# A change to a kernel

A Trainium2 kernel in raw Bass. Each change is traced through the code before it is run; then its result is given, and at the end why.

## The inputs

From the reference program:

~~~python
D_MODEL = 2048
BATCH = 1
SEQ = 512
DEPTH = 2
CHUNK = 64
Q_BLOCK = 2 * CHUNK
N_A = (DEPTH + 1) // 2
N_B = DEPTH - N_A
D_RNN = 5 * D_MODEL // 4
LRU_BLOCKS = 10
LRU_BW = D_RNN // LRU_BLOCKS
CONV_W = 4
LRU_C = 8.0
N_HEADS = 16
HEAD_DIM = 128
D_ATTN = N_HEADS * HEAD_DIM
EPS = 1e-6
kernel_name = "hawk_stickbreak_yoco_trunk"
_drawn_inputs = setup_inputs
def setup_inputs(seed: int = 0) -> dict:
    key = jax.random.key(seed)
    ks = jax.random.split(key, 20)
    def nrm(k, shape, scale):
        return jax.random.normal(k, shape, jnp.float32) * scale
    x = nrm(ks[0], (BATCH, SEQ, D_MODEL), 1.0)
    a_norm = 1.0 + nrm(ks[1], (N_A, D_MODEL), 0.01)
    a_w_in = nrm(ks[2], (N_A, D_MODEL, 2 * D_RNN), D_MODEL ** -0.5)
    a_conv_w = nrm(ks[3], (N_A, CONV_W, D_RNN), CONV_W ** -0.5)
    a_conv_b = nrm(ks[4], (N_A, D_RNN), 0.01)
    a_w_r = nrm(ks[5], (N_A, LRU_BLOCKS, LRU_BW, LRU_BW), LRU_BW ** -0.5)
    a_b_r = nrm(ks[6], (N_A, D_RNN), 0.01)
    a_w_i = nrm(ks[7], (N_A, LRU_BLOCKS, LRU_BW, LRU_BW), LRU_BW ** -0.5)
    a_b_i = nrm(ks[8], (N_A, D_RNN), 0.01)
    u = jax.random.uniform(ks[9], (N_A, D_RNN), jnp.float32, minval=0.9, maxval=0.999)
    a_root = u ** (1.0 / LRU_C)
    a_lambda = jnp.log(a_root) - jnp.log1p(-a_root)
    a_w_out = nrm(ks[10], (N_A, D_RNN, D_MODEL), D_RNN ** -0.5)
    kv_norm = 1.0 + nrm(ks[11], (D_MODEL,), 0.01)
    w_kv = nrm(ks[12], (D_MODEL, 2 * D_ATTN), D_MODEL ** -0.5)
    b_norm = 1.0 + nrm(ks[13], (N_B, D_MODEL), 0.01)
    b_w_in = nrm(ks[14], (N_B, D_MODEL, 2 * D_ATTN), D_MODEL ** -0.5)
    b_w_out = nrm(ks[15], (N_B, D_ATTN, D_MODEL), D_ATTN ** -0.5)
    final_norm = 1.0 + nrm(ks[16], (D_MODEL,), 0.01)
    return {
        "x": x, "a_norm": a_norm, "a_w_in": a_w_in, "a_conv_w": a_conv_w,
        "a_conv_b": a_conv_b, "a_w_r": a_w_r, "a_b_r": a_b_r, "a_w_i": a_w_i,
        "a_b_i": a_b_i, "a_lambda": a_lambda, "a_w_out": a_w_out,
        "kv_norm": kv_norm, "w_kv": w_kv, "b_norm": b_norm, "b_w_in": b_w_in,
        "b_w_out": b_w_out, "final_norm": final_norm,
    }
def setup_inputs(seed=0):
    import zlib
    import numpy as np
    out = dict(_drawn_inputs(seed))
    spreads = {}
    factors = {'a_norm': 8.0,
     'a_b_r': 8.0,
     'a_b_i': 8.0,
     'kv_norm': 8.0,
     'b_norm': 8.0,
     'final_norm': 5.808}
    for name, (base, spread) in spreads.items():
        noise = np.random.default_rng([zlib.crc32(name.encode()), seed]).standard_normal(out[name].shape)
        drawn = base * np.exp(spread * noise) if base else spread * noise
        out[name] = __import__('jax').numpy.asarray(drawn.astype(out[name].dtype))
    for name, factor in factors.items():
        out[name] = (out[name] * factor).astype(out[name].dtype)
    return out
~~~

## The kernel

This version passes the check below. Parts that the changes do not touch are left out, as marked.

~~~python
from contextlib import ExitStack
import concourse.bass as bass
from concourse import mybir
F32 = mybir.dt.float32
F32R = mybir.dt.float32r
ACT = mybir.ActivationFunctionType
ALU = mybir.AluOpType
AX = mybir.AxisListType
P = 128
S = 512
D = 2048
R = 2560
KD = D // P
KR = R // P
TT = S // P
HEADS = 16
PAIRS = HEADS // 2
BLOCKS = 10
EPS = 1e-6
LRU_C = 8.0
SCALE = float(P) ** -0.5
RING = 4
# ... lines 23 to 34 stand in the diff
GAIN_ROWS, A_ROWS, B_ROWS = (C_GA, KD), (0, C_BI), (C_BI, C_GA - C_BI)
X_CHUNKS = (0, 2, 4, 8, 12, 16)
FULL_GROUPS, U_HALF, U_LAST = 3, 48, 56
Z_AT = {3: (4, 0), 2: (5, 0), 0: (5, 384), 1: (6, 0)}
WT_AT = {0: (4, 0), 1: (5, 0), 3: (5, 384), 2: (6, 0)}
W_OFF = {0: 0, 1: 128, 2: 384, 3: 768}
K_OFF = {0: 0, 1: 129, 2: 386, 3: 771}
WT_OFF = {0: 0, 1: 512, 3: 896, 2: 1024}
# ... lines 43 to 48 stand in the diff
    with ExitStack() as ctx:
        def sb(name, shape, dt=F32, scope=ctx):
            return scope.enter_context(nc.sbuf_tensor(name, shape, dt))
        def gap(name, size, scope=ctx):
            sb(name, [P, size // 4], F32, scope)
        def sem(name):
            return ctx.enter_context(nc.semaphore(name))
        ident = sb("ident", [P, P])
        ones = sb("ones", [P, P])
        cT = sb("cT", [P, NC])
# ... lines 59 to 63 left out
        rs_tok = sb("rs_tok", [P, TT])
# ... lines 65 to 67 left out
        rb = sb("rb", [P, S])
        stage = sb("stage", [P, RING, 512])
        w_hi = sb("w_hi", [P, RING, 512], F32R)
        w_lo = sb("w_lo", [P, RING, 512], F32R)
        x_hi = sb("x_hi", [P, KD, S], F32R)
        x_lo = sb("x_lo", [P, KD, S], F32R)
        with ExitStack() as mem12:
            y_hi = sb("y_hi", [P, KR, S], F32R, mem12)
            y_lo = sb("y_lo", [P, KR, S], F32R, mem12)
# ... lines 77 to 81 left out
            with ExitStack() as mem1:
# ... lines 83 to 85 left out
                gate = sb("gate", [P, 2, S], F32, mem1)
                rbuf = sb("rbuf", [P, 2, S], F32, mem1)
                tbuf = sb("tbuf", [P, 2, S], F32, mem1)
                abuf = sb("abuf", [P, 2, S], F32, mem1)
                xbp = sb("xbp", [P, 2, S + 4], F32, mem1)
            with ExitStack() as mem2:
# ... lines 92 to 97 stand in the diff
            x1_f = sb("x1_f", [P, 4, S], F32, mem34)
            with ExitStack() as mem3:
                q_hi = sb("q_hi", [P, 2, S], F32R, mem3)
                q_lo = sb("q_lo", [P, 2, S], F32R, mem3)
                k_hi = sb("k_hi", [P, 2, S], F32R, mem3)
                k_lo = sb("k_lo", [P, 2, S], F32R, mem3)
                v_hi = sb("v_hi", [P, TT, 2 * P], F32R, mem3)
                v_lo = sb("v_lo", [P, TT, 2 * P], F32R, mem3)
                sg = sb("sg", [P, 2, S], F32, mem3)
                kf = sb("kf", [P, 2, S], F32, mem3)
# ... lines 108 to 118 left out
        ps = [ctx.enter_context(nc.psum_tensor(f"ps{b}", [P, S], F32)) for b in range(8)]
# ... lines 120 to 124 left out
        hi_ready = sem("hi_ready")
        lo_ready = sem("lo_ready")
        w_used = sem("w_used")
# ... lines 128 to 141 left out
        rb_ready = sem("rb_ready")
# ... lines 143 to 164 left out
        x1_lo_ready = sem("x1_lo_ready")
        acc_step = sem("acc_step")
        stat_ready = sem("stat_ready")
        g_taken = sem("g_taken")
        g_sig = sem("g_sig")
        sg_ready = sem("sg_ready")
# ... lines 171 to 176 stand in the diff
        sig_ready = sem("sig_ready")
        stick_ready = sem("stick_ready")
        wgt_masked = sem("wgt_masked")
        wgt_ready = sem("wgt_ready")
        wt_turned = sem("wt_turned")
        wt_hi_ready = sem("wt_hi_ready")
        wt_lo_ready = sem("wt_lo_ready")
        pv_done = sem("pv_done")
        o_f = sem("o_f")
        o_hi_ready = sem("o_hi_ready")
        o_lo_ready = sem("o_lo_ready")
# ... lines 188 to 192 left out
        rs_ready = sem("rs_ready")
        scaled_a = sem("scaled_a")
        scaled_b = sem("scaled_b")
        stored = sem("stored")
        def f(ap):
            return ap.bitcast(F32)
# ... lines 199 to 212 stand in the diff
            def load(src, j, first, u):
                if not first:
                    sp.wait_ge(lo_ready, u - RING + 1)
                dst = stage[:, j % RING, :]
                if src.shape[0] == 2 * P:
                    dst = dst.rearrange("p (k c) -> p k c", k=2)
                    src = src.rearrange("(k p) c -> p k c", p=P)
                sp.dma_start(dst, src).then_inc(stage_full[j % RING], 16)
            def at(col, width=256):
                return bass.ds(col if isinstance(col, int) else sp.snap(col), width)
            def src1(n, j):
                j = j % 18
                if j >= 16:
                    w = a_w_r if j == 16 else a_w_i
# ... lines 227 to 233 stand in the diff
                sp.dma_start(dst[first:first + src.shape[0], :], src).then_inc(signal, 16)
            def load_x(c):
                a, b = P * X_CHUNKS[c], P * X_CHUNKS[c + 1]
                sp.dma_start(xraw[:, :, a:b], x_v[:, :, a:b]).then_inc(x_in[c], 16)
# ... lines 238 to 253 left out
            for j in range(RING, N1):
                load(src1(j // 18, j), j, False, U1 + j)
            with sp.Fori(1, B1) as it:
                for j in range(N1):
                    load(src1(it * 2 + j // 18, j), j, False, it * N1 + (U1 + j))
            with sp.Fori(0, B2) as it:
                for j in range(N2):
# ... lines 261 to 269 stand in the diff
                    src = b_w_out[0, P * k:P * k + P, 512 * c:512 * c + 512]
                else:
                    k, c = 2 * (j % 8), 6 + (j - U_HALF) // 8
                    src = b_w_out[0, P * k:P * k + 2 * P, 256 * c:256 * c + 256]
                load(src, j, False, U4 + j)
                if j == 14:
                    sp.wait_ge(o_lo_ready, 1 + HEADS)
                    g_row = final_norm.rearrange("(a n) -> a n", a=1)
                    sp.dma_start(g_fin[:, :], g_row.to_broadcast([P, D])).then_inc(g_fin_in, 16)
            o_v = out.rearrange("b (t p) n -> (b t) p n", p=P)
            for t in range(TT):
                for half, scaled in ((1, scaled_b), (0, scaled_a)):
                    sp.wait_ge(scaled, t + 1)
                    c = D // 2 * half
                    sp.dma_start(o_v[t, :, c:c + D // 2], x2[:, t, c:c + D // 2]).then_inc(stored, 16)
            sp.wait_ge(stored, 16 * 2 * TT)
        @block.tensor
        def _(pe):
            def product(dst, a_hi, a_lo, b_hi, b_lo, start, stop, check=True):
                for n, (a, b) in enumerate(((a_hi, b_hi), (a_hi, b_lo), (a_lo, b_hi))):
                    mm = pe.matmul(dst, a, b, start=start and n == 0, stop=stop and n == 2,
                                   skip_group_check=not check)
                return mm
            def unit_t(j, u, bank, m_hi, m_lo, k0, k_end):
                pe.wait_ge(lo_ready, u + 1)
                s = j % RING
                for kk in range(2):
                    for m in range(2):
                        c = 256 * kk + P * m
                        mm = product(ps[bank + m][:, :], w_hi[:, s, c:c + P], w_lo[:, s, c:c + P],
                                     m_hi[:, k0 + kk, :], m_lo[:, k0 + kk, :],
                                     k0 + kk == 0, k0 + kk == k_end - 1)
                mm.then_inc(w_used, 1)
# ... lines 303 to 315 left out
            def spread(nth):
                pe.wait_ge(diag_ready, nth)
                pe.matmul(ps[4][:, :], ones[:, :], diag[:, :, :].rearrange("p t n -> p (t n)"),
                          start=True, stop=True).then_inc(rs_spread, 1)
            def unit1(it, j):
                u = it * N1 + (U1 + j)
                b, jj = j // 18, j % 18
# ... lines 323 to 345 left out
            with pe.Fori(0, B1 - 1) as it:
                for j in range(TURN, N1 + TURN):
                    unit1(it, j)
            for j in range(TURN, N1):
                unit1(B1 - 1, j)
            with pe.Fori(0, B2) as it:
                for j in range(N2):
# ... lines 353 to 377 stand in the diff
                    mm = product(ps[bank][:, c:c + n], q_hi[:, h, P * i:P * i + P], q_lo[:, h, P * i:P * i + P],
# ... lines 379 to 386 stand in the diff
                        mm = pe.transpose(ps[bank][:, c + P * (i - k):c + P * (i - k) + P],
# ... lines 388 to 434 stand in the diff
                                   is_transpose=True, start=m == 0, stop=False, skip_group_check=True)
                return mm
            def unit4(j):
                if j < U_HALF:
                    k, c, heads, n = j % KD, j // KD, 1, 4
                else:
                    k, c, heads, n = 2 * (j % 8), FULL_GROUPS, 2, 2
                if c == 0:
                    pe.wait_ge(o_lo_ready, 1 + k + 1)
                if k == 0:
                    pe.wait_ge(x1_f_ready, 4 * c + n)
                pe.wait_ge(lo_ready, U4 + j + 1)
                s, w = j % RING, 512 // heads
                for kk in range(heads):
# ... lines 449 to 455 stand in the diff
                        mm = product(ps[4 * (c % 2) + t][:, 0:w], o_hi[:, k + kk, P * t:P * t + P],
                                     o_lo[:, k + kk, P * t:P * t + P], w_hi[:, s, w * kk:w * kk + w],
                                     w_lo[:, s, w * kk:w * kk + w], False, k + kk == KD - 1, check=False)
                mm.then_inc(w_used, 1)
            def last_columns():
                pe.wait_ge(x1_f_ready, KD)
                for t in range(TT):
                    add_x1(ps[t], t, KD - 2, 2)
                    for j in range(8):
                        if t == 0:
                            pe.wait_ge(lo_ready, U4 + U_LAST + j + 1)
                        hi_w, lo_w = (last_hi, last_lo) if j < 4 else (w_hi, w_lo)
                        for kk in range(2):
                            k, c = 2 * j + kk, 256 * kk
                            mm = product(ps[t][:, 0:256], o_hi[:, k, P * t:P * t + P], o_lo[:, k, P * t:P * t + P],
# ... lines 471 to 477 stand in the diff
        @block.scalar
        def _(act):
            def split_hi(phase, j, slot):
# ... lines 481 to 486 stand in the diff
                nc.scalar.activation(w_hi[:, slot, 256:512], stage[:, slot, 256:512], ACT.Identity,
                                     scale=cT[:, col + 1:col + 2]).then_inc(hi_ready, 1)
            def hi(phase, j, u):
                act.wait_ge(stage_full[u % RING], 16 * (u // RING + 1))
                if u >= RING:
                    act.wait_ge(w_used, u - RING + 1)
                split_hi(phase, j, u % RING)
            def hi_at(phase, n, base, it, last, q):
                ph, j, off = ahead(phase, n, last, q)
                slot = off % RING
                first = base + off - slot
                act.wait_ge(stage_full[slot], it * (4 * n) + (4 * first + 16))
                act.wait_ge(w_used, it * n + (base + off - RING + 1))
                split_hi(ph, j, slot)
            def x_parts(a, b):
                for k in range(a, b):
                    act.wait_ge(x_turned, k + 1)
                    nc.scalar.copy(x_hi[:, k, :], ps[4 + k % 4][:, :]).then_inc(x_hi_ready, 1)
# ... lines 505 to 524 left out
            def work1(it, pos):
# ... lines 526 to 535 left out
                if pos in range(18, 26) or pos in range(36, 44):
# ... lines 537 to 548 left out
                    if rel == 1:
# ... lines 550 to 553 left out
                        for m in range(2):
                            nc.scalar.activation(abuf[:, m, :], rbuf[:, m, :], ACT.Exp,
                                                 scale=c_neg[:, bass.ds(t0 + m, 1)]).then_inc(a_ready, 1)
# ... lines 557 to 575 left out
            def work2(it, pos):
                for b in range(2):
                    if pos == 10 * b + 11:
                        for m in range(2):
                            act.wait_ge(res_step, it * 8 + (4 * b + m + 3))
                            act.wait_ge(acc_step, it * 4 + (2 * b + m + 1))
# ... lines 582 to 584 left out
            def body2(it, last):
                for q in range(N2):
                    hi_at(2, N2, U2, it, last, q)
                    work2(it, q + LOOK)
                    if last and q + LOOK == 26:
                        act.wait_ge(sqrt_in, 2)
                        nc.scalar.activation(small[:, 1, :], small[:, 1, :], ACT.Sqrt).then_inc(sqrt_out, 1)
# ... lines 592 to 644 stand in the diff
            def square(bank, w, t, c, nth):
                act.wait_ge(x2_taken, nth)
                nc.scalar.activation(bank[:, 0:w], bank[:, 0:w], ACT.Square,
                                     accum_out=ss5[:, t, c:c + 1]).then_inc(x2_sq, 1)
            def squares(c):
                for t in range(TT):
                    square(ps[4 * (c % 2) + t], 512 if c < FULL_GROUPS else 256, t, c, TT * c + t + 1)
            for u in range(AHEAD, N4):
                act.wait_ge(stage_full[u % RING], 16 * ((U4 + u) // RING + 1))
                if u < U_LAST:
                    act.wait_ge(w_used, U4 + u - RING + 1)
                    split_hi(4, u, u % RING)
                elif u < U_LAST + 4:
                    nc.scalar.activation(last_hi[:, u % RING, :], stage[:, u % RING, :],
                                         ACT.Copy).then_inc(hi_ready, 1)
                else:
                    act.wait_ge(w_used, U4 + u - 8 + 1)
# ... lines 662 to 665 left out
            act.wait_ge(lo_ready, UEND)
            for t in range(TT):
# ... lines 668 to 672 left out
                act.wait_ge(rs_ready, 3 + t)
                nc.scalar.activation(x2[:, t, 0:D // 2], x2[:, t, 0:D // 2], ACT.Identity,
                                     scale=rs_tok[:, t:t + 1]).then_inc(scaled_a, 1)
        @block.vector
        def _(dve):
# ... lines 678 to 681 left out
                dve.wait_ge(dve_small, own[0])
            def lo(phase, j, slot, u):
                dve.wait_ge(hi_ready, u + 1)
                col = gain_column(phase, j)
# ... lines 686 to 691 stand in the diff
                nc.vector.scalar_tensor_tensor(w_lo[:, slot, 256:512], stage[:, slot, 256:512],
                                               cT[:, col + 1:col + 2], f(w_hi[:, slot, 256:512]),
                                               ALU.mult, ALU.subtract).then_inc(lo_ready, 1)
            def lo_at(phase, n, base, it, last, q):
                ph, j, off = ahead(phase, n, last, q)
                lo(ph, j, off % RING, it * n + (base + off))
            def rsqrt(total, mean, root, tmp, dst, nth, meanwhile=None):
# ... lines 699 to 706 left out
                nc.vector.tensor_tensor(dst, root, tmp, ALU.mult).then_inc(rs_ready, 1)
                dve.wait_ge(rs_ready, nth)
# ... lines 709 to 712 left out
            def take_rb(nth):
                dve.wait_ge(rs_spread, nth)
                nc.vector.tensor_copy(rb[:, :], ps[4][:, :]).then_inc(rb_ready, 1)
                dve.wait_ge(rb_ready, nth)
# ... lines 717 to 762 left out
            def work1(it, pos):
                for b in range(2):
# ... lines 765 to 805 left out
                    if rel == 22:
# ... lines 807 to 811 left out
                        for m in range(2):
                            dve.wait_ge(u_ready, t0 + (m + 1))
                            nc.vector.tensor_tensor_scan(rbuf[:, m, :], abuf[:, m, :], tbuf[:, m, :], 0.0,
                                                         ALU.mult, ALU.add).then_inc(h_ready, 1)
                    if rel == 23:
                        for m in range(2):
                            dve.wait_ge(h_ready, t0 + (m + 1))
                            nc.vector.tensor_tensor(gate[:, m, :], rbuf[:, m, :], gate[:, m, :],
                                                    ALU.mult).then_inc(y_ready, 1)
# ... lines 821 to 829 left out
            def work2(it, pos):
                for b in range(2):
                    if pos == 10 * b + 10:
                        dve.wait_ge(w_used, it * N2 + (U2 + 10 * b + 10))
                        for part in range(2):
# ... lines 835 to 841 stand in the diff
                                    dve.wait_ge(res_step, it * 8 + (4 * b + m + 1))
                                    ins = nc.vector.tensor_tensor(x1[:, m:m + 1, :], x1[:, m:m + 1, :],
                                                                  f(x_lo[:, tile, :]), ALU.add)
                                ins.then_inc(res_step, 1)
                    if pos == 10 * b + 12:
                        for m in range(2):
                            tile = bass.ds(it * 4 + (2 * b + m), 1)
                            dve.wait_ge(x1_hi_ready, it * 4 + (2 * b + m + 1))
                            nc.vector.tensor_tensor(x_lo[:, tile, :], x1[:, m:m + 1, :], f(x_hi[:, tile, :]),
                                                    ALU.subtract).then_inc(x1_lo_ready, 1)
            def body2(it, last):
                for q in range(N2):
                    lo_at(2, N2, U2, it, last, q)
                    work2(it, q + LOOK)
                    if last and q + LOOK == 26:
                        dve.wait_ge(stat_ready, 1)
                        rsqrt(ps[5][:, 0:TT], small[:, 0, :], small[:, 1, :], small[:, 2, :], rs_tok[:, :], 2)
                        diagonals()
# ... lines 860 to 932 stand in the diff
            def take(bank, t, c, w):
                nc.vector.tensor_tensor(x2[:, t, c:c + w], bank[:, 0:w], g_fin[:, c:c + w],
                                        ALU.mult).then_inc(x2_taken, 1)
            for u in range(AHEAD, N4):
                if U_LAST <= u < U_LAST + 4:
                    dve.wait_ge(hi_ready, U4 + u + 1)
                    nc.vector.tensor_tensor(last_lo[:, u % RING, :], stage[:, u % RING, :],
                                            f(last_hi[:, u % RING, :]), ALU.subtract).then_inc(lo_ready, 1)
                else:
                    lo(4, u, u % RING, U4 + u)
                if u in (20, 36, 52):
# ... lines 944 to 946 left out
                    dve.wait_ge(w_used, U4 + KD * (c + 1))
                    for t in range(TT):
                        take(ps[4 * (c % 2) + t], t, 512 * c, 512)
            dve.wait_ge(w_used, U4 + U_LAST)
# ... lines 951 to 1044 left out
~~~

## The check

Each version is built for the chip and then run in the instruction-level simulator with its race detector on. The run must end, and the outputs must be finite and agree with the reference within bounds. A version can fail by a data race, a semaphore race, a deadlock, NaN or inf, wrong values, a read of memory that it has not written, or a refusal by the build. The simulator fills memory that was never written with NaN and refuses most reads of bytes that still belong to an earlier tile.

## Change 1, to the kernel above

~~~diff
--- before.py
+++ after.py
@@ -23,12 +23,13 @@
 AHEAD = 12
 LOOK = AHEAD - RING
 TURN = 10
-N1, N2, N3, N4 = 36, 20, 32, 64
-B1, B2, B3 = BLOCKS // 2, KD // 4, PAIRS
+N1, N2, NV, N3, N4 = 36, 20, 16, 24, 64
+B1, B2, BV, B3 = BLOCKS // 2, KD // 4, TT, PAIRS // 2
 U1 = 0
 U2 = U1 + N1 * B1
-U3 = U2 + N2 * B2
-U4 = U3 + N3 * B3
+UV = U2 + N2 * B2
+U3 = UV + NV * BV
+U4 = U3 + N3 * PAIRS
 UEND = U4 + N4
 C_CONV, C_CB, C_BR, C_BI, C_LAM, C_GKV, C_GB, C_GA = 0, 80, 100, 120, 140, 160, 176, 192
 NC = 208
@@ -43,6 +44,8 @@
 BANK_COLS = ((4, 0, 512), (5, 512, 512), (6, 1024, 256))
 I_ORDER = (3, 2, 0, 1)
 LINE_GAP = 192
+V_STORE, V_LOAD = 9, 18
+NEXT = {1: 2, 2: "v", "v": 3, 3: 4}
 LOG1P_TERMS = (1 / 17, 1 / 15, 1 / 13, 1 / 11, 1 / 9, 1 / 7, 1 / 5, 1 / 3)
 def build(nc, x, a_norm, a_w_in, a_conv_w, a_conv_b, a_w_r, a_b_r, a_w_i, a_b_i, a_lambda, a_w_out,
           kv_norm, w_kv, b_norm, b_w_in, b_w_out, final_norm, out):
@@ -92,6 +95,8 @@
                 x1 = sb("x1", [P, 2, S], F32, mem2)
                 sq = sb("sq", [P, 2, S], F32, mem2)
                 acc = sb("acc", [P, S], F32, mem2)
+        with ExitStack() as memv:
+            v_f = sb("v_f", [P, 2, TT, 512], F32, memv)
         with ExitStack() as mem34:
             o_hi = sb("o_hi", [P, HEADS, S], F32R, mem34)
             o_lo = sb("o_lo", [P, HEADS, S], F32R, mem34)
@@ -171,6 +176,9 @@
         qk_f = sem("qk_f")
         qk_hi_ready = sem("qk_hi_ready")
         qk_lo_ready = sem("qk_lo_ready")
+        v_taken = sem("v_taken")
+        v_stored = sem("v_stored")
+        v_in = sem("v_in")
         v_hi_ready = sem("v_hi_ready")
         v_lo_ready = sem("v_lo_ready")
         z_ready = sem("z_ready")
@@ -199,14 +207,19 @@
         def gain_column(phase, j):
             if phase == 1:
                 return C_GA + 2 * (j % 18 % 8) if j % 18 < 16 else None
+            if phase == "v":
+                return C_GKV + j % KD
             if phase == 3:
-                return (C_GB if j // 8 < 2 else C_GKV) + 2 * (j % 8)
+                return (C_GKV if j // 8 % 3 == 1 else C_GB) + 2 * (j % 8)
             return None
+        def bank3(half, j):
+            return 2 * ((3 * half + j // 8) % 2)
         def ahead(phase, n, last, q):
             u = q + AHEAD
             if u < n or not last:
                 return phase, u % n, u
-            return phase + 1, u - n, u
+            return NEXT[phase], u - n, u
+        v_scratch = nc.dram_tensor("v_scratch", (S, D), F32).ap().rearrange("(t p) n -> p t n", p=P)
         block = ctx.enter_context(nc.Block())
         @block.sync
         def _(sp):
@@ -227,7 +240,7 @@
                     return w[0, at(n, 1), :, :].rearrange("a r c -> (a r) c")
                 return a_w_in[0, 256 * (j % 8):256 * (j % 8) + 256, at(n * 256 + (j // 8) * R)]
             def src3(p, j):
-                w, half = ((b_w_in[0], 1), (b_w_in[0], 0), (w_kv, 0), (w_kv, 1))[j // 8]
+                w, half = ((b_w_in[0], 0), (w_kv, 0), (b_w_in[0], 1))[j // 8]
                 w = w.rearrange("r (n c) -> n r c", c=256)
                 return w[at(p + half * PAIRS, 1), 256 * (j % 8):256 * (j % 8) + 256, :].rearrange("n r c -> (n r) c")
             def rows_of(dst, first, src, signal):
@@ -261,9 +274,30 @@
                     rows = 256 * (j % 10)
                     load(a_w_out[0, rows:rows + 256, at(it * 512 + 256 * (j // 10))], j, False,
                          it * N2 + (U2 + j))
-            with sp.Fori(0, B3) as it:
+            def v_store(c):
+                for t in range(TT):
+                    sp.wait_ge(v_taken, TT * c + t + 1)
+                    sp.dma_start(v_scratch[:, t, 512 * c:512 * c + 512], v_f[:, c % 2, t, :]).then_inc(v_stored, 16)
+            def v_load(p):
+                sp.dma_start(f(v_lo[:, :, :]), v_scratch[:, :, at(p * (2 * P), 2 * P)]).then_inc(v_in, 16)
+            for c in range(BV):
+                for j in range(NV):
+                    load(w_kv[P * j:P * j + P, D + 512 * c:D + 512 * c + 512], j, False, UV + NV * c + j)
+                    if c and j == V_STORE:
+                        v_store(c - 1)
+            for j in range(N3):
+                load(src3(0, j), j, False, U3 + j)
+                if j == V_STORE:
+                    v_store(BV - 1)
+                if j == V_LOAD:
+                    sp.wait_ge(v_stored, 16 * TT * BV)
+                    v_load(0)
+            with sp.Fori(1, PAIRS) as it:
                 for j in range(N3):
                     load(src3(it, j), j, False, it * N3 + (U3 + j))
+                    if j == V_LOAD:
+                        sp.wait_ge(pv_done, it * 2)
+                        v_load(it)
             for j in range(N4):
                 if j < U_HALF:
                     k, c = j % KD, j // KD
@@ -353,25 +387,39 @@
                     jj = j % 10
                     if j < 10:
                         pe.wait_ge(y_lo_ready, 1 + 2 * jj + 2)
-                    unit_t(j, it * N2 + (U2 + j), 2 * (j // 10), y_hi, y_lo, 2 * jj, KR)
-            def proj3(j, u):
-                if j < 24:
-                    unit_t(j, u, 2 * (j // 8 % 2), x_hi, x_lo, 2 * (j % 8), KD)
-                    return
+                    unit_t(j, it * N2 + (U2 + j), 4 * (j // 10), y_hi, y_lo, 2 * jj, KR)
+            def unit_v(c, j):
+                u = UV + NV * c + j
+                if c == 0:
+                    pe.wait_ge(x1_lo_ready, j + 1)
+                elif j == 0 and c == 1:
+                    pe.wait_ge(rb_ready, 2)
+                elif j == 0:
+                    pe.wait_ge(v_taken, TT * (c - 1))
                 pe.wait_ge(lo_ready, u + 1)
                 s = j % RING
-                for kk in range(2):
-                    k = 2 * (j % 8) + kk
-                    for t in range(TT):
-                        mm = product(ps[2 + t // 2][:, 256 * (t % 2):256 * (t % 2) + 256],
-                                     x_hi[:, k, P * t:P * t + P], x_lo[:, k, P * t:P * t + P],
-                                     w_hi[:, s, 256 * kk:256 * kk + 256], w_lo[:, s, 256 * kk:256 * kk + 256],
-                                     k == 0 and t % 2 == 0, k == KD - 1, check=False)
+                for t in range(TT):
+                    mm = product(ps[4 * (c % 2) + t][:, :], x_hi[:, j, P * t:P * t + P], x_lo[:, j, P * t:P * t + P],
+                                 w_hi[:, s, :], w_lo[:, s, :], j == 0, j == KD - 1)
                 mm.then_inc(w_used, 1)
-            def scores(p, h):
-                pe.wait_ge(qk_lo_ready, p * 4 + 4)
+            for c in range(BV):
+                for j in range(NV):
+                    if c == 0 and j == 6:
+                        pe.wait_ge(acc_step, 2 + KD)
+                        for t in range(TT):
+                            mm = pe.matmul(ps[5][:, t:t + 1], acc[:, P * t:P * t + P], ones[:, 0:1],
+                                           start=True, stop=True)
+                        mm.then_inc(stat_ready, 1)
+                    if c == 0 and j == TURN:
+                        spread(2)
+                    unit_v(c, j)
+            def proj3(it, half, j):
+                u = it * (2 * N3) + (U3 + N3 * half + j)
+                unit_t(j, u, bank3(half, j % N3), x_hi, x_lo, 2 * (j % 8), KD)
+            def scores(it, half, h):
+                pe.wait_ge(qk_lo_ready, it * 8 + (4 * half + 4))
                 if h == 1:
-                    pe.wait_ge(wt_lo_ready, p * 6 + 3)
+                    pe.wait_ge(wt_lo_ready, it * 12 + (6 * half + 3))
                 for i in I_ORDER:
                     bank, c = Z_AT[i]
                     n = P * (i + 1)
@@ -379,8 +427,8 @@
                                  k_hi[:, h, 0:n], k_lo[:, h, 0:n], True, True, check=False)
                     if i != 2:
                         mm.then_inc(z_ready, 1)
-            def turn_weights(p, h):
-                pe.wait_ge(wgt_ready, p * 8 + (4 * h + 4))
+            def turn_weights(it, half, h):
+                pe.wait_ge(wgt_ready, it * 16 + (8 * half + 4 * h + 4))
                 for k in (0, 1, 3, 2):
                     bank, c = WT_AT[k]
                     for i in range(k, TT):
@@ -388,47 +436,39 @@
                                           wgt[:, W_OFF[i] + P * k:W_OFF[i] + P * k + P], ident[:, :])
                     if k != 1:
                         mm.then_inc(wt_turned, 1)
-            def values(p, h):
-                pe.wait_ge(wt_lo_ready, p * 6 + (3 * h + 3))
-                pe.wait_ge(v_lo_ready, p * 4 + 4)
+            def values(it, half, h):
+                pe.wait_ge(wt_lo_ready, it * 12 + (6 * half + 3 * h + 3))
+                pe.wait_ge(v_lo_ready, it * 2 + (half + 1))
                 if h == 1:
-                    pe.wait_ge(o_f, p * 2 + 1)
+                    pe.wait_ge(o_f, it * 4 + (2 * half + 1))
                 for k in range(TT):
                     a, n = WT_OFF[k], S - P * k
                     mm = product(ps[7][:, P * k:S], v_hi[:, k, P * h:P * h + P], v_lo[:, k, P * h:P * h + P],
                                  wt_hi[:, a:a + n], wt_lo[:, a:a + n], k == 0, k == TT - 1, check=False)
                 mm.then_inc(pv_done, 1)
+            def pair_rest(it, half, next_unit):
+                for j in range(TURN, N3 + TURN):
+                    if j == 18:
+                        scores(it, half, 0)
+                    if j == 22:
+                        turn_weights(it, half, 0)
+                    if j == 24:
+                        scores(it, half, 1)
+                    if j == 26:
+                        values(it, half, 0)
+                    if j == 28:
+                        turn_weights(it, half, 1)
+                    if j == 30:
+                        values(it, half, 1)
+                    if j < N3:
+                        proj3(it, half, j)
+                    else:
+                        next_unit(j - N3)
             for j in range(TURN):
-                if j < 8:
-                    pe.wait_ge(x1_lo_ready, 2 * j + 2)
-                if j == 6:
-                    pe.wait_ge(acc_step, 2 + KD)
-                    for t in range(TT):
-                        mm = pe.matmul(ps[5][:, t:t + 1], acc[:, P * t:P * t + P], ones[:, 0:1],
-                                       start=True, stop=True)
-                    mm.then_inc(stat_ready, 1)
-                proj3(j, U3 + j)
-            spread(2)
-            def pair_rest(p, next_unit):
-                for j in range(TURN, N3 + TURN):
-                    if j == 26:
-                        scores(p, 0)
-                    if j == 30:
-                        turn_weights(p, 0)
-                    if j == 32:
-                        scores(p, 1)
-                    if j == 34:
-                        values(p, 0)
-                    if j == 36:
-                        turn_weights(p, 1)
-                    if j == 38:
-                        values(p, 1)
-                    if j < 32:
-                        proj3(j, p * N3 + (U3 + j))
-                    else:
-                        next_unit(j - 32)
+                proj3(0, 0, j)
             with pe.Fori(0, B3 - 1) as it:
-                pair_rest(it, lambda j: proj3(j, it * N3 + (U3 + N3 + j)))
+                pair_rest(it, 0, lambda j: proj3(it, 1, j))
+                pair_rest(it, 1, lambda j: proj3(it, 0, 2 * N3 + j))
             def add_x1(bank, t, k0, n):
                 for m in range(n):
                     mm = pe.matmul(bank[:, P * m:P * m + P], x1_f[:, (k0 + m) % 4, P * t:P * t + P], ident[:, :],
@@ -449,7 +489,7 @@
                     for t in range(TT):
                         if k + kk == 0:
                             if c == 0 and t == 2:
-                                pe.wait_ge(v_lo_ready, 4 * PAIRS)
+                                pe.wait_ge(g_taken, 2 * PAIRS)
                             turned = add_x1(ps[4 * (c % 2) + t], t, 4 * c, n)
                             if n == 4 and t == TT - 1:
                                 turned.then_inc(x1_f_used, 1)
@@ -471,7 +511,8 @@
                                          hi_w[:, j % 4, c:c + 256], lo_w[:, j % 4, c:c + 256],
                                          False, k == KD - 1, check=False)
                     mm.then_inc(tile_done, 1)
-            pair_rest(B3 - 1, unit4)
+            pair_rest(B3 - 1, 0, lambda j: proj3(B3 - 1, 1, j))
+            pair_rest(B3 - 1, 1, unit4)
             for j in range(TURN, U_LAST):
                 unit4(j)
             last_columns()
@@ -481,6 +522,10 @@
                 col = gain_column(phase, j)
                 if col is None:
                     nc.scalar.activation(w_hi[:, slot, :], stage[:, slot, :], ACT.Copy).then_inc(hi_ready, 1)
+                    return
+                if phase == "v":
+                    nc.scalar.activation(w_hi[:, slot, :], stage[:, slot, :], ACT.Identity,
+                                         scale=cT[:, col:col + 1]).then_inc(hi_ready, 1)
                     return
                 nc.scalar.activation(w_hi[:, slot, 0:256], stage[:, slot, 0:256], ACT.Identity,
                                      scale=cT[:, col:col + 1])
@@ -592,53 +637,67 @@
             with act.Fori(0, B2 - 1) as it:
                 body2(it, False)
             body2(B2 - 1, True)
-            def sticks(p, h, tiles):
+            def bodyv(c):
+                for q in range(NV):
+                    hi_at("v", NV, UV, c, c == BV - 1, q)
+                    if q + LOOK == NV:
+                        act.wait_ge(w_used, UV + NV * (c + 1))
+                        if c == 0:
+                            act.wait_ge(rs_ready, 2)
+                        if c >= 2:
+                            act.wait_ge(v_stored, 16 * TT * (c - 1))
+                        for t in range(TT):
+                            nc.scalar.activation(v_f[:, c % 2, t, :], ps[4 * (c % 2) + t][:, :], ACT.Identity,
+                                                 scale=rs_tok[:, t:t + 1]).then_inc(v_taken, 1)
+            for c in range(BV):
+                bodyv(c)
+            def sticks(it, half, h, tiles):
                 for i in tiles:
                     bank, c = Z_AT[i]
                     n = P * (i + 1)
-                    act.wait_ge(z_ready, p * 6 + (3 * h + bank - 3))
+                    act.wait_ge(z_ready, it * 12 + (6 * half + 3 * h + bank - 3))
                     nc.scalar.activation(keep[:, K_OFF[i]:K_OFF[i] + n], ps[bank][:, c:c + n], ACT.Sigmoid,
                                          scale=-SCALE).then_inc(sig_ready, 1)
                     nc.scalar.activation(wgt[:, W_OFF[i]:W_OFF[i] + n], ps[bank][:, c:c + n], ACT.Sigmoid,
                                          scale=SCALE).then_inc(sig_ready, 1)
-            def turned_hi(p, h):
+            def turned_hi(it, half, h):
                 for n, (bank, a, w) in enumerate(BANK_COLS):
-                    act.wait_ge(wt_turned, p * 6 + (3 * h + n + 1))
+                    act.wait_ge(wt_turned, it * 12 + (6 * half + 3 * h + n + 1))
                     nc.scalar.copy(wt_hi[:, a:a + w], ps[bank][:, 0:w]).then_inc(wt_hi_ready, 1)
-            def out_hi(p, h):
-                act.wait_ge(o_f, p * 2 + (h + 1))
-                nc.scalar.copy(o_hi[:, bass.ds(p * 2 + h, 1), :], kf[:, h:h + 1, :]).then_inc(o_hi_ready, 1)
-            def work3(p, pos):
-                if pos == 8:
+            def out_hi(it, half, h):
+                act.wait_ge(o_f, it * 4 + (2 * half + h + 1))
+                nc.scalar.copy(o_hi[:, bass.ds(it * 4 + (2 * half + h), 1), :],
+                               kf[:, h:h + 1, :]).then_inc(o_hi_ready, 1)
+            def work3(it, half, pos):
+                for at, (dst, c) in ((8, (q_hi, 0)), (15, (k_hi, 2))):
+                    if pos == at:
+                        for m in range(2):
+                            act.wait_ge(qk_f, it * 8 + (4 * half + c + m + 1))
+                            nc.scalar.copy(dst[:, m, :], kf[:, m, :]).then_inc(qk_hi_ready, 1)
+                if pos == 20:
+                    act.wait_ge(v_in, it * 32 + (16 * half + 16))
+                    nc.scalar.copy(v_hi[:, :, :], f(v_lo[:, :, :])).then_inc(v_hi_ready, 1)
+                if pos in (17, 23):
+                    sticks(it, half, pos // 23, (3, 2))
+                if pos in (18, 24):
+                    sticks(it, half, pos // 24, (0, 1))
+                if pos == 24:
+                    act.wait_ge(qk_lo_ready, it * 8 + (4 * half + 4))
                     for m in range(2):
-                        act.wait_ge(g_taken, p * 2 + (m + 1))
-                        act.wait_ge(o_lo_ready, p * 2 + 1)
+                        act.wait_ge(g_taken, it * 4 + (2 * half + m + 1))
                         nc.scalar.activation(kf[:, m, :], sg[:, m, :], ACT.Sigmoid).then_inc(g_sig, 1)
-                for at, (dst, c) in ((15, (q_hi, 0)), (23, (k_hi, 2))):
-                    if pos == at:
-                        for m in range(2):
-                            act.wait_ge(qk_f, p * 4 + (c + m + 1))
-                            nc.scalar.copy(dst[:, m, :], kf[:, m, :]).then_inc(qk_hi_ready, 1)
-                if pos == 31:
-                    act.wait_ge(w_used, p * N3 + (U3 + N3))
-                    for t in range(TT):
-                        nc.scalar.activation(v_hi[:, t, :], ps[2 + t // 2][:, 256 * (t % 2):256 * (t % 2) + 256],
-                                             ACT.Identity, scale=rs_tok[:, t:t + 1]).then_inc(v_hi_ready, 1)
-                if pos in (25, 31):
-                    sticks(p, pos // 31, (3, 2))
-                if pos in (26, 32):
-                    sticks(p, pos // 32, (0, 1))
-                if pos in (29, 35):
-                    turned_hi(p, pos // 35)
-                if pos in (34, 38):
-                    out_hi(p, pos // 38)
-            def body3(p, last):
-                for q in range(N3):
-                    if q + LOOK == 23:
-                        work3(p, q + LOOK)
-                    hi_at(3, N3, U3, p, last, q)
-                    if q + LOOK != 23:
-                        work3(p, q + LOOK)
+                if pos in (21, 27):
+                    turned_hi(it, half, pos // 27)
+                if pos in (26, 30):
+                    out_hi(it, half, pos // 30)
+            def body3(it, last):
+                for half in range(2):
+                    for q in range(N3):
+                        if q + LOOK == 15:
+                            work3(it, half, q + LOOK)
+                        hi_at(3, 2 * N3, U3, it, last, N3 * half + q)
+                        if q + LOOK != 15:
+                            work3(it, half, q + LOOK)
             with act.Fori(0, B3 - 1) as it:
                 body3(it, False)
             body3(B3 - 1, True)
@@ -686,6 +745,11 @@
                 if col is None:
                     nc.vector.tensor_tensor(w_lo[:, slot, :], stage[:, slot, :], f(w_hi[:, slot, :]),
                                             ALU.subtract).then_inc(lo_ready, 1)
+                    return
+                if phase == "v":
+                    nc.vector.scalar_tensor_tensor(w_lo[:, slot, :], stage[:, slot, :], cT[:, col:col + 1],
+                                                   f(w_hi[:, slot, :]), ALU.mult,
+                                                   ALU.subtract).then_inc(lo_ready, 1)
                     return
                 nc.vector.scalar_tensor_tensor(w_lo[:, slot, 0:256], stage[:, slot, 0:256], cT[:, col:col + 1],
                                                f(w_hi[:, slot, 0:256]), ALU.mult, ALU.subtract)
@@ -835,7 +899,7 @@
                             for m in range(2):
                                 tile = bass.ds(it * 4 + (2 * b + m), 1)
                                 if part == 0:
-                                    sums = ps[2 * b + m][:, :].rearrange("p (a n) -> p a n", a=1)
+                                    sums = ps[4 * b + m][:, :].rearrange("p (a n) -> p a n", a=1)
                                     ins = nc.vector.tensor_tensor(x1[:, m:m + 1, :], sums,
                                                                   f(x_hi[:, tile, :]), ALU.add)
                                 else:
@@ -860,73 +924,78 @@
             with dve.Fori(0, B2 - 1) as it:
                 body2(it, False)
             body2(B2 - 1, True)
-            take_rb(2)
+            for c in range(BV):
+                for q in range(NV):
+                    lo_at("v", NV, UV, c, c == BV - 1, q)
+                    if c == 0 and q + LOOK == 12:
+                        take_rb(2)
             dve.wait_ge(mask_made, 3)
-            def sticks(p, h, tiles):
+            def sticks(it, half, h, tiles):
                 for i in tiles:
                     n, idx = P * (i + 1), I_ORDER.index(i)
                     a, w = K_OFF[i], W_OFF[i]
-                    dve.wait_ge(sig_ready, p * 16 + (8 * h + 2 * idx + 2))
+                    dve.wait_ge(sig_ready, it * 32 + (16 * half + 8 * h + 2 * idx + 2))
                     back = keep[:, a + n - 1::-1] if a == 0 else keep[:, a + n - 1:a - 1:-1]
                     nc.vector.tensor_tensor_scan(back, back, masked[:, S - 1:S - 1 - n if n < S else None:-1], 1.0,
                                                  ALU.mult, ALU.max).then_inc(stick_ready, 1)
                 for i in tiles:
                     n, idx = P * (i + 1), I_ORDER.index(i)
                     a, w = K_OFF[i], W_OFF[i]
-                    dve.wait_ge(stick_ready, p * 8 + (4 * h + idx + 1))
-                    dve.wait_ge(wgt_masked, p * 8 + (4 * h + idx + 1))
+                    dve.wait_ge(stick_ready, it * 16 + (8 * half + 4 * h + idx + 1))
+                    dve.wait_ge(wgt_masked, it * 16 + (8 * half + 4 * h + idx + 1))
                     nc.vector.tensor_tensor(wgt[:, w:w + n], wgt[:, w:w + n], keep[:, a + 1:a + 1 + n],
                                             ALU.mult).then_inc(wgt_ready, 1)
-            def turned_lo(p, h):
+            def turned_lo(it, half, h):
                 for n, (bank, a, w) in enumerate(BANK_COLS):
-                    dve.wait_ge(wt_hi_ready, p * 6 + (3 * h + n + 1))
+                    dve.wait_ge(wt_hi_ready, it * 12 + (6 * half + 3 * h + n + 1))
                     nc.vector.tensor_tensor(wt_lo[:, a:a + w], ps[bank][:, 0:w], f(wt_hi[:, a:a + w]),
                                             ALU.subtract).then_inc(wt_lo_ready, 1)
-            def out_f(p, h):
-                dve.wait_ge(pv_done, p * 2 + (h + 1))
-                dve.wait_ge(qk_lo_ready, p * 4 + 4)
+            def out_f(it, half, h):
+                dve.wait_ge(pv_done, it * 4 + (2 * half + h + 1))
+                dve.wait_ge(sg_ready, it * 4 + (2 * half + h + 1))
                 nc.vector.tensor_tensor(kf[:, h, :], ps[7][:, :], sg[:, h, :], ALU.mult).then_inc(o_f, 1)
-            def work3(p, pos):
-                if pos == 8:
-                    dve.wait_ge(w_used, p * N3 + (U3 + 8))
+            def work3(it, half, pos):
+                for at, c in ((8, 0), (15, 2)):
+                    if pos == at:
+                        bank = bank3(half, 4 * c)
+                        dve.wait_ge(w_used, it * (2 * N3) + (U3 + N3 * half + 4 * c + 8))
+                        if c == 0:
+                            dve.wait_ge(o_lo_ready, it * 4 + (2 * half + 1))
+                        else:
+                            dve.wait_ge(qk_lo_ready, it * 8 + (4 * half + 2))
+                        for m in range(2):
+                            nc.vector.tensor_tensor(kf[:, m, :], ps[bank + m][:, :], rb[:, :],
+                                                    ALU.mult).then_inc(qk_f, 1)
+                if pos == 20:
+                    dve.wait_ge(v_hi_ready, it * 2 + (half + 1))
+                    nc.vector.tensor_tensor(v_lo[:, :, :], f(v_lo[:, :, :]), f(v_hi[:, :, :]),
+                                            ALU.subtract).then_inc(v_lo_ready, 1)
+                if pos == 24:
+                    dve.wait_ge(w_used, it * (2 * N3) + (U3 + N3 * half + 24))
                     for m in range(2):
-                        nc.vector.tensor_tensor(sg[:, m, :], ps[m][:, :], rb[:, :], ALU.mult).then_inc(g_taken, 1)
-                if pos == 9:
+                        nc.vector.tensor_tensor(sg[:, m, :], ps[bank3(half, 16) + m][:, :], rb[:, :],
+                                                ALU.mult).then_inc(g_taken, 1)
+                if pos in (18, 24):
+                    sticks(it, half, pos // 24, (3, 2))
+                if pos in (19, 25):
+                    sticks(it, half, pos // 25, (0, 1))
+                if pos == 25:
                     for m in range(2):
-                        dve.wait_ge(g_sig, p * 2 + (m + 1))
+                        dve.wait_ge(g_sig, it * 4 + (2 * half + m + 1))
                         nc.vector.tensor_tensor(sg[:, m, :], sg[:, m, :], kf[:, m, :],
                                                 ALU.mult).then_inc(sg_ready, 1)
-                for at, bank, c in ((15, 2, 0), (23, 0, 2)):
-                    if pos == at:
-                        dve.wait_ge(w_used, p * N3 + (U3 + at + 1))
-                        if c == 0:
-                            dve.wait_ge(sg_ready, p * 2 + 2)
-                        else:
-                            dve.wait_ge(qk_lo_ready, p * 4 + 2)
-                        for m in range(2):
-                            nc.vector.tensor_tensor(kf[:, m, :], ps[bank + m][:, :], rb[:, :],
-                                                    ALU.mult).then_inc(qk_f, 1)
-                if pos == 31:
-                    for t in range(TT):
-                        dve.wait_ge(v_hi_ready, p * 4 + (2 * (t // 2) + 2))
-                        v_sums = ps[2 + t // 2][:, 256 * (t % 2):256 * (t % 2) + 256]
-                        nc.vector.scalar_tensor_tensor(v_lo[:, t, :], v_sums, rs_tok[:, t:t + 1], f(v_hi[:, t, :]),
-                                                       ALU.mult, ALU.subtract).then_inc(v_lo_ready, 1)
-                if pos in (26, 32):
-                    sticks(p, pos // 32, (3, 2))
-                if pos in (27, 33):
-                    sticks(p, pos // 33, (0, 1))
-                if pos in (29, 35):
-                    turned_lo(p, pos // 35)
-                if pos in (34, 38):
-                    out_f(p, pos // 38)
-            def body3(p, last):
-                for q in range(N3):
-                    if q + LOOK == 23:
-                        work3(p, q + LOOK)
-                    lo_at(3, N3, U3, p, last, q)
-                    if q + LOOK != 23:
-                        work3(p, q + LOOK)
+                if pos in (21, 27):
+                    turned_lo(it, half, pos // 27)
+                if pos in (26, 30):
+                    out_f(it, half, pos // 30)
+            def body3(it, last):
+                for half in range(2):
+                    for q in range(N3):
+                        if q + LOOK == 15:
+                            work3(it, half, q + LOOK)
+                        lo_at(3, 2 * N3, U3, it, last, N3 * half + q)
+                        if q + LOOK != 15:
+                            work3(it, half, q + LOOK)
             with dve.Fori(0, B3 - 1) as it:
                 body3(it, False)
             body3(B3 - 1, True)
~~~

### Trace

1. The diff, hunk by hunk.
- Constants: NV=16, BV=4, N3=24, B3=4, UV=260, U3=324, U4=516; V_STORE, V_LOAD and NEXT are added.
- SBUF: `v_f`, 16 KiB, in its own scope between mem12 and mem34.
- Semaphores `v_taken`, `v_stored`, `v_in`; DRAM `v_scratch`.
- `gain_column`, `bank3`, `ahead`.
- SP: `src3` order, `v_store`, `v_load`, phase v loads.
- PE: phase 2 banks 0,1 and 4,5; `unit_v` on banks 0-3 and 4-7; `proj3`, scores, turns and values re-indexed by `it, half`; a `g_taken` wait in unit4.
- ACT: one-column split, `bodyv`, v_hi copied from v_lo, gate sigmoid at pos 24.
- DVE: one-column lo, bank `4*b+m`, later `take_rb(2)`, in-place v_lo, gate at pos 24.

2. Unit arithmetic. 180+80=260, 260+64=324, 324+24*8=516, so U4 is as before. All bases and counts divide by 4, so `4*first+16` fits: unit 260 uses slot 0 and waits 1056 = 16*(65+1). At phase v's last trip q=4 gives u=16, so `NEXT["v"]`, j=0, off=16, global 260+48+16=324. At phase 3's last trip n=48, so u=48 maps to unit 516. This closes.

3. Weights and gains. `unit_v` j loads rows 128j, V columns from D, as [128,512]; `C_GKV + j % KD` is that row block's gain. Phase 3 order is query, key, gate; `j // 8 % 3 == 1` selects the KV gain for the key. For j=24..47 this repeats. Correct.

4. Does phase v overwrite live PSUM? In the last phase 2 trip DVE reads banks 0,1 at pos 10 (q=2). The lo of unit UV is at q=8, later on DVE, and `unit_v` waits for `lo_ready`. The statistic in bank 5 waits `acc_step` 18, which needs tile 15, whose sums were in bank 5. Spread 2 fills bank 4, and c=1 waits `rb_ready` 2. c=2 waits `v_taken` 4 and c=3 waits 8. Each closes.

5. Can `take_rb(2)` block? DVE reaches it after lo 16, whose hi waits for 13 used units; PE has issued spread 2 before unit 10. Diagonals come at q=18 of phase 2, when lo 10 is already made. PE's statistic stands before unit 6, and hi 10 already needs units 0..6. No cycle.

6. `v_f` aliases the start of y_hi and then of o_hi. ACT writes it after `w_used` UV+16, beyond every phase 2 matmul. The first o_hi write follows o_f, pv_done, v_lo_ready, v_hi_ready, v_in, and `v_load(0)`, issued after `sp.wait_ge(v_stored, 16 * TT * BV)`, i.e. 256. That is the total of all 16 stores, so it can be met only by all of them. DRAM read after write closes too.

7. Reuse of `v_f` within phase v. Slot c%2=0 is written at c=0 and again at c=2:
`if c >= 2: act.wait_ge(v_stored, 16 * TT * (c - 1))`, which is 64 at c=2.
The stores are
`sp.dma_start(v_scratch..., v_f[:, c % 2, t, :]).then_inc(v_stored, 16)`, four per chunk.
Chunk 0's go out after load 25 (c=1, j=9), chunk 1's after load 41 (c=2, j=9), counted from UV.
Can chunk 1's stores be in flight when ACT waits for 64? `v_store(1)` waits only `v_taken` 5..8. Those come from ACT at c=1, where `c >= 2` is false, so nothing there waits for `v_stored`. SP itself waits for `v_stored` only at 256.
ACT reaches its wait at c=2 q=8, after the hi of off=20, unit 32+20=52. That hi needs load 52, which SP issues after load 41 and `v_store(1)`. So on every schedule all eight stores have been issued before the wait is tested.

8. Does something else separate the two groups? Loads in between wait `lo_ready`. Both groups come from SP, but the Trainium skill's DMA page says completion is not FIFO per issuing engine, and that DMAs in flight sharing one semaphore can let one's early completions fill the count for the other. For example, three whole stores of chunk 0 give 48 and one of chunk 1 gives 16: the wait for 64 passes while the fourth chunk 0 store still reads `v_f[:, 0, 3, :]`, which ACT then overwrites.
At c=3 the wait is 128, the stores of chunk 2 (after load 57) precede load 68, needed by off=20, so up to 192 can be issued. By the counts alone, the wait could be met by different increments. This is likely a fault in the synchronization, though the long time between chunks makes wrong data unlikely.

9. `v_in`: load 0 is followed by load `it` only after `pv_done >= it*2`, which follows consumption of the earlier load. One DMA is in flight, and 16 per pair matches `it*32 + (16*half+16)`. v_lo is filled through an F32 view and rewritten as F32R by DVE before PE reads it. v_hi is rewritten only after the previous pair's values. Sound.

10. Phase 3 banks. Half 0 uses 0,2,0 and half 1 uses 2,0,2. The gate's unit 16 overwrites bank 0, read at pos 8 (q=0); its lo comes at q=4. Half 1's first unit overwrites bank 2, read at q=7; its lo comes at q=12. The next key uses the bank after the gate read at q=16, and its lo comes at q=20. Unit4 on banks 2,3 waits `g_taken` 16, the last pair's gate in bank 2. Closes.

11. Phase 3 progress. ACT at q=16 splits unit 28, needing 25 used units; PE must pass `scores(...,1)` at 24, which needs turned lo from pos 21. At q=22 it needs 31 used, past `values(...,1)`, which needs o_f of head 0 from pos 26. Both producers are earlier. SP at j=18 waits the previous pair's pv_done, needing only the next pair's first units. No cycle.

12. kf and sg. The key read waits qk_lo_ready +2; the gate sigmoid waits +4 before overwriting kf; out_f waits sg_ready; the next pair waits o_lo_ready. The o_lo, mask and qk_lo producers stand in omitted lines, so no finding rests on them.

13. Ranking. Values, banks and progress trace cleanly. The one fault is the partial wait on `v_stored`, first met at c=2 with 64 wanted and 128 issued, independent of timing. A semaphore race is forecast; a pass remains possible if the detector counts DMAs of one queue as completing in order.

Verdict before the run: it fails with a semaphore race (chance of passing: 33 in 100).

### Result

The version deadlocked.

~~~text
DeadlockException: Deadlock detected!
simulate(): machine quiescent with 44 timeline(s) still parked — deadlock:
  core 0 I-10361: parked on SemWait { wait: SyncWait { sync_type: semaphore, id: 112, ant_name: Some("hi_ready"), wait_mode: sem_ge_imm, wait_value: Some(521), wait_reg: None }, receive_overhead_ns: 7 }
  core 0 I-10758: parked on SemWait { wait: SyncWait { sync_type: semaphore, id: 167, ant_name: Some("sig_ready"), wait_mode: sem_ge_reg, wait_value: None, wait_reg: Some("Pool_tmp_10755") }, receive_overhead_ns: 35 }
  core 0 I-5110: parked on SemWait { wait: SyncWait { sync_type: semaphore, id: 155, ant_name: Some("g_taken"), wait_mode: sem_ge_imm, wait_value: Some(16), wait_reg: None }, receive_overhead_ns: 29 }
[cut]
~~~

## Trying a fix

Two printed waits belong here. I-10361 wants `hi_ready` 521, the lo of unit 520 = `U4 + 4`; PE's `g_taken` 16 guards bank 2 in `unit4(0)`. In the last half DVE's q=16 runs `lo_at` before `work3` at pos 24, where the gate makes `g_taken` 15 and 16. That lo needs ACT's hi 520, which needs `w_used` 517, so `unit4(0)` must finish; it waits for the gate. The moved gate and the new PE wait close this cycle; step 11 missed it.

`g_taken` must come before lo 520. Pos 23, after lo 519, supplies it: hi 519 already needs `w_used` 516, the gate's own wait.

If the count fault of steps 7 and 8 is real, it is separate, and SP must collect earlier stores before issuing a new group.

~~~diff
--- before.py
+++ after.py
@@ -276,4 +276,6 @@
                          it * N2 + (U2 + j))
             def v_store(c):
+                if c:
+                    sp.wait_ge(v_stored, 16 * TT * c)
                 for t in range(TT):
                     sp.wait_ge(v_taken, TT * c + t + 1)
@@ -971,5 +973,5 @@
                     nc.vector.tensor_tensor(v_lo[:, :, :], f(v_lo[:, :, :]), f(v_hi[:, :, :]),
                                             ALU.subtract).then_inc(v_lo_ready, 1)
-                if pos == 24:
+                if pos == 23:
                     dve.wait_ge(w_used, it * (2 * N3) + (U3 + N3 * half + 24))
                     for m in range(2):
~~~

The gate at pos 23 waits only for the half's 24 units, so `unit4(0)` gets `g_taken` 16 before lo 520 is asked for. ACT's sigmoid stays at pos 24 and the product at pos 25, so `sg` and `kf` keep their order. SP's new wait depends only on stores already issued and orders later increments after those that ACT counts. The main risk is left-out Pool code or a race that the deadlock hid. Chance of passing: 80 in 100.

The patched version passed the check.

The pass confirms that moving the gate to pos 23 opens the cycle; the patched version was not run on a chip. It cures the deadlock and keeps the change's reordered phases. By the code SP's new wait orders the store groups. The "must" above is too strict: a separate semaphore for each slot of `v_f` would also keep the counts apart. SP's later loads stand behind the new wait.

## Why change 1 failed

The rule comes from the code and the Trainium skill's PSUM page: VectorE's queue is strict FIFO, so an increment that stands behind a wait cannot help to satisfy it. A chip would hang too (not run).

In the original kernel `unit4(0)` waited on `v_lo_ready` from pos 31. The lo before it, unit U4+3, needed only all 32 projection units, so nothing ahead of that producer needed a unit of phase 4.

The trace in hindsight. Step 11 went wrong. It reads "ACT at q=16 splits unit 28, needing 25 used units; PE must pass `scores(...,1)` at 24". The 25th unit in the last half is unit4(0). The step checked only the scores ahead of it and not the wait inside it, `pe.wait_ge(g_taken, 2 * PAIRS)`.

Step 10 quoted that same wait and closed it as bank protection, without asking what stands before the sixteenth increment on DVE. "No cycle" in step 11 and "progress trace cleanly" in step 13 are therefore false. So is "The one fault is the partial wait on `v_stored`" in step 13. The forecast semaphore race was not what the run reported.

The counts in steps 7 and 8 hold: 128 may be issued when 64 is awaited, and 192 when 128 is. An increment that a wait did not count races only if it is ordered neither after the wait nor after the increments that it counted. Chunk 1's had the second: before load 41 SP waits for the lo of unit 37, whose load stands behind chunk 0's stores on each of the 16 engines of SP's queue. In the patched version SP's wait supplies the second too.

The example in step 8 is false. Each store covers 128 partitions and has an increment on each of 16 engines. Within one ring, chunk 1's increment is a write that comes after the reads of chunk 0's stores there, so a whole store of chunk 1 cannot finish while the fourth store of chunk 0 still reads.

To carry over. When a change moves a producer or adds a wait in a kernel that prepares units ahead, take each wait inside a unit. Check that nothing ahead of its producer in the producer's own queue needs, directly or through other engines, that unit to be used already. The peeled last trip, where the look-ahead reaches into the next phase, needs its own check.
